# A change to a kernel

A Trainium2 kernel in raw Bass. Each change is traced through the code before it is run; then its result is given, and at the end why.

## The inputs

From the reference program:

~~~python
D_MODEL = 2048
BATCH = 1
SEQ = 256
DEPTH = 2
N_META = 16
HEAD_DIM = 64
SSM_WIDTH = D_MODEL // 2
SSM_GROUP = 16
SSM_GROUPS = SSM_WIDTH // SSM_GROUP
SSM_STATE = 64
FOX_WIDTH = D_MODEL // 4
FOX_HEADS = FOX_WIDTH // HEAD_DIM
DSA_WIDTH = D_MODEL - SSM_WIDTH - FOX_WIDTH
DSA_HEADS = DSA_WIDTH // HEAD_DIM
KV_RANK = D_MODEL // 16
IDX_HEADS = 16
IDX_DIM = 64
TOPK_MAX = 256
ROPE_THETA = 500000.0
ROT_DIM = HEAD_DIM // 4
D_FF = 11 * D_MODEL // 4
CONV_WIDTH = 3
Q_BLOCK = 128
LN_EPS = 1e-5
RMS_EPS = 1e-6
NEG_INF = -1e30
DT_MIN = 0.001
DT_MAX = 0.1
ALPHA = (2.0 * DEPTH) ** 0.25
BETA = (8.0 * DEPTH) ** -0.25
IN_SPLITS = (SSM_WIDTH, FOX_WIDTH, FOX_WIDTH, FOX_WIDTH, FOX_HEADS, DSA_WIDTH, KV_RANK,
             IDX_HEADS * IDX_DIM, IDX_DIM, IDX_HEADS)
IN_WIDTH = sum(IN_SPLITS)
SPLIT_POINTS = tuple(int(s) for s in np.cumsum(IN_SPLITS)[:-1])
GROUP_SPLIT_POINTS = (SSM_WIDTH, SSM_WIDTH + FOX_WIDTH)
kernel_name = 'hybrid_s5_fox_dsa_trunk'
~~~

The reference program's inputs, by name, type and shape:

~~~text
x: float32 [1, 256, 2048]
meta_tokens: float32 [16, 2048]
ln_in_g: float32 [2048]
ln_in_b: float32 [2048]
w_in: float32 [2, 2048, 4312]
ssm_lam_re: float32 [2, 64, 64]
ssm_lam_im: float32 [2, 64, 64]
ssm_log_dt: float32 [2, 64]
ssm_b_re: float32 [2, 64, 64, 16]
ssm_b_im: float32 [2, 64, 64, 16]
ssm_c_re: float32 [2, 64, 16, 64]
ssm_c_im: float32 [2, 64, 16, 64]
ssm_d: float32 [2, 1024]
ssm_glu_w: float32 [2, 1024, 1024]
ssm_glu_b: float32 [2, 1024]
fox_f_bias: float32 [2, 8]
kv_norm_g: float32 [2, 128]
w_kv_up: float32 [2, 128, 1024]
mix_norm_g: float32 [2, 2048]
w_out: float32 [2, 2048, 2048]
ln1_g: float32 [2, 2048]
ln1_b: float32 [2, 2048]
w_up: float32 [2, 2048, 11264]
conv_w: float32 [2, 3, 11264]
conv_b: float32 [2, 11264]
w_down: float32 [2, 5632, 2048]
ln2_g: float32 [2, 2048]
ln2_b: float32 [2, 2048]
~~~

## The kernel

This version passes the check below. Parts that the changes do not touch are left out, as marked.

~~~python
from contextlib import ExitStack
import concourse.bass as bass
import numpy as np
from concourse import mybir
F32 = mybir.dt.float32
F32R = mybir.dt.float32r
ALU = mybir.AluOpType
ACT = mybir.ActivationFunctionType
AX_X = mybir.AxisListType.X
P = 128
D_MODEL, SEQ, N_META, DEPTH = 2048, 256, 16, 2
NT = SEQ + N_META
HEAD = 64
# ... lines 14 to 18 left out
D_FF = 11 * D_MODEL // 4
ALPHA = (2.0 * DEPTH) ** 0.25
# ... lines 21 to 24 left out
SCALE = HEAD ** -0.5
TWO_PI_LOW = 6.283185
ROUND = 12582912.0
DT = D_MODEL // P
FT = D_FF // P
UT = SSM_W // P
ST = SSM_W // GROUP * STATE // P
MASK_T = 96
QT = [(s, min(MASK_T, NT - s)) for s in range(0, NT, MASK_T)]
NQ = len(QT)
KB = 4
SLOTS = 4
PHASES = {"in": (15, DT // KB, 1), "glu": (4, UT // KB, 4), "late": (2, DT // KB, 2), "gated": (8, UT // KB, 4),
# ... lines 38 to 42 left out
def first_block(layer, phase):
    names = list(PHASES)
    return layer * BLOCKS_PER_LAYER + sum(PHASES[n][0] * PHASES[n][1] for n in names[:names.index(phase)])
def first_group(layer, phase):
    names = list(PHASES)
    return layer * GROUPS_PER_LAYER + sum(PHASES[n][0] for n in names[:names.index(phase)])
def first_split(layer, phase):
    return layer * SPLIT_PER_LAYER + sum(PHASES[n][0] * PHASES[n][1] for n in SPLIT[:SPLIT.index(phase)])
def first_low(layer, phase):
    mine = ("in",) if phase == "in" else ("late", "gated", "fox", "out", "up", "down")
    size = {p: PHASES[p][0] * PHASES[p][1] for p in mine}
    return layer * sum(size.values()) + sum(size[p] for p in mine[:mine.index(phase)])
U0, CKV, FFIW, IQ0, FK0, FV0, FQ0, DQ0, IK, PADT = 0, 8, 9, 10, 18, 22, 26, 30, 34, 35
CH = 4
NJ = NT // CH
# ... lines 58 to 73 left out
CHUNKS = DT // 2
PIVOT = 3 * DT // 4
LAST_T0 = (N_META - 2, N_META)
UNITS = 2 * HEADS * NQ
S_BANKS = (4, 5, 3)
V_BANKS = (4, 5, 3, 0, 1, 7)
Y_BANKS = (2, 2, 2, 4, 5, 6)
# ... lines 81 to 92 left out
for _name, _cols in (("ln_in_g", DT), ("ln_in_b", DT), ("ln1_g", DEPTH * DT), ("ln1_b", DEPTH * DT),
                     ("ln2_g", DEPTH * DT), ("ln2_b", DEPTH * DT), ("mix_g", DEPTH * DT),
                     ("conv", DEPTH * FT * 8), ("glu_b", DEPTH * UT),
                     ("d_skip", DEPTH * UT), ("kv_g", DEPTH), ("f_bias", DEPTH),
                     ("lam_re", DEPTH * ST), ("lam_im", DEPTH * ST), ("log_dt", DEPTH * ST)):
# ... lines 98 to 102 left out
def hybrid_trunk(nc, x, stream, consts, params, ssm_b, ssm_c, w_kv, out):
    with ExitStack() as ctx:
# ... lines 105 to 108 left out
        def place(name, shape, dt=F32, at=None):
            size = 4 * int(np.prod(shape[1:]))
            where = cursor["at"] if at is None else at
            t = nc.alloc_sbuf_tensor_at(name, shape, dt, offset=where)
            if at is None:
                cursor["at"] += (size + 31) // 32 * 32
            return t, where + (size + 31) // 32 * 32
        h, _ = place("h", [P, DT, NT])
        x_lo, _ = place("x_lo", [P, DT, NT], F32R, at=base)
        raw, _ = place("raw", [P, SLOTS, KB, 2 * P])
        w_hi, _ = place("w_hi", [P, SLOTS, KB, 2 * P], F32R)
        par, _ = place("par", [P, PARAM_COLS])
        ones, _ = place("ones_p", [P, P])
        rstd, _ = place("rstd", [P, NT])
# ... lines 123 to 130 stand in the diff
        cpar, e = place("cpar", [P, 2, 8], at=e)
        w_lo, e = place("w_lo", [P, SLOTS, KB, 2 * P], F32R, at=e)
        w_lo_end = e
        hsum, _ = place("hsum", [P, 2, NT], at=ffn_end)
        assert e <= nc.sbuf_usable_end, (e, nc.sbuf_usable_end)
        end = nc.sbuf_usable_end
        sq_first, _ = place("sq_first", [P, DT, NT], at=high)
        sq_down, e = place("sq_down", [P, DT, NT], at=w_lo_end)
        assert e <= end, (e, end)
        proj, e = place("proj", [P, 36, NT], at=high)
        kv, e = place("kv", [P, 8, NT], at=e)
        y_lo = [place("gated_lo", [P, UT, NT], F32R, at=e)[0], place("attended_lo", [P, UT, NT], F32R, at=high)[0]]
        in_lo = [place("in_lo_a", [P, SLOTS // 2, KB, 2 * P], F32R, at=e)[0]]
        yssm, e = place("yssm", [P, UT, NT], at=e)
        gated_w = [place(f"gated_w{b}", [P, KB, 2 * P], F32R, at=a)[0] for b, a in enumerate(
            (high + 4 * NT * IQ0, high + 4 * NT * IQ0 + 4 * KB * 2 * P, high + 4 * NT * FV0, e))]
# ... lines 147 to 153 left out
        sq_out, _ = place("sq_out", [P, DT, NT], at=mixer_end)
# ... lines 155 to 166 left out
        y_at = (end - DT * NT * 4) // 32 * 32
        assert e <= y_at and w_lo_end <= y_at
        y_hi, e = place("y_hi", [P, DT, NT], F32R, at=y_at)
# ... lines 170 to 174 left out
        more_lo, e = place("in_lo_b", [P, SLOTS // 2, KB, 2 * P], F32R, at=e)
# ... lines 176 to 191 left out
        ps = ctx.enter_context(nc.psum_tensor("ps", [P, 8, 512], F32))
        def const(name, rows=P, cols=None):
            at, n = CONST[name]
            return cst[0:rows, at:at + (cols or n)]
        def rope_tile(r):
            if r < 9:
                return proj[:, IQ0 + r - 1 if r else IK, :]
            return kv[:, r - 9, :] if r < 13 else proj[:, DQ0 + r - 13, :]
# ... lines 200 to 205 left out
        def w_low(phase, slot):
            if phase == "in":
                return in_lo[slot // 2][:, slot % 2, :, :]
            return gated_w[slot][:, :, :] if phase in ("late", "gated", "fox", "out") else w_lo[:, slot, :, :]
        def rope_bank(r):
            return 2 if r >= 12 else 7
        def param(name, at, n=1, rows=P):
            o = PARAM[name][0] + at
            return par[0:rows, o:o + n]
        w_loaded = [sem(f"w_loaded{s}") for s in range(SLOTS)]
        block_used = sem("block_used")
        hi_made, in_lo_made, lo_made = sem("hi_made"), sem("in_lo_made"), sem("lo_made")
        psum_free = sem("psum_free")
# ... lines 219 to 224 left out
        h_made, xhi_made, xlo_made = sem("h_made"), sem("xhi_made"), sem("xlo_made")
        dt_made, freq_made, trig_made, c_made = (sem(n) for n in ("dt_made", "freq_made", "trig_made", "c_made"))
        turns_made, table_made, abs_made, zeroed = (sem(n) for n in ("turns_made", "table_made", "abs_made", "zeroed"))
# ... lines 228 to 243 left out
        yhi_made, ylo_made = sem("yhi_made"), sem("ylo_made")
# ... lines 245 to 250 left out
        def _(sp):
# ... lines 252 to 254 left out
            for b in range(SLOTS):
                sp.dma_start(raw[:, b, :, :], stream[b].rearrange("p (k m) -> p k m", k=KB)).then_inc(w_loaded[b], 16)
            for l in range(DEPTH):
                mixer, gates, ffn = (first_block(l, p) + SLOTS for p in ("in", "glu", "late"))
                end_at = min(first_block(l + 1, "in") + SLOTS, DEPTH * BLOCKS_PER_LAYER)
                for first, last, free, count in ((mixer, gates, in_lo_made, first_low(l, "in")),
                                                 (gates, ffn, block_used, gates - SLOTS),
                                                 (ffn, end_at, lo_made, first_low(l, "late"))):
                    with sp.Fori(0, (last - first) // SLOTS) as it:
                        for b in range(SLOTS):
                            src = stream[bass.ds(it * SLOTS + (first + b), 1), :, :].rearrange("a p (k m) -> p (a k) m", k=KB)
                            sp.wait_ge(free, it * SLOTS + (count + b + 1))
                            sp.dma_start(raw[:, b, :, :], src).then_inc(w_loaded[b], 16)
            for c in range(4):
                sp.wait_ge(h_made, CHUNKS * 2 * DEPTH + 2 * (c + 1))
# ... lines 270 to 272 left out
        def _(pool):
            nc.gpsimd.memset(ones[:, :], 1.0).then_inc(ones_made, 1)
            for l in range(DEPTH):
                if l:
                    pool.wait_ge(mean_made, 2 * l + 1)
                pool.dma_start(cst[:, :], consts).then_inc(mix_loaded, 16)
                pool.dma_start(wkv[:, :], w_kv[l]).then_inc(mix_loaded, 16)
                pool.dma_start(b_st[:, :, :, :, :], ssm_b[l]).then_inc(mix_loaded, 16)
                pool.dma_start(c_st[:, :, :, :, :], ssm_c[l]).then_inc(mix_loaded, 16)
# ... lines 282 to 290 stand in the diff
                with pe.Fori(0, groups // body) as it:
                    for g in range(body):
                        pe.wait_ge(psum_free, it * body + g0 + g + 1)
                        for b in range(blocks):
# ... lines 295 to 301 stand in the diff
                                mm = pe.matmul(ps[:, 4, 0:NT], ones[:, :], hsum[:, k, :], start=k == 0, stop=k == 1)
                            mm.then_inc(pivot_made, 1)
            def split_block(phase, slot, b, bank, tiles, rhs, ready=None, t0=0, part=range(KB)):
                lo_w = w_low(phase, slot)
                for kk in part:
                    k = b * KB + kk
                    if ready and k % 2 == 0:
                        pe.wait_ge(*ready(k))
                    hi, lo = (x[:, t0:NT] for x in rhs(k))
                    for j in range(2):
                        acc = ps[:, bank + j, t0:NT]
                        cols = slice(j * P, j * P + P)
                        pe.matmul(acc, lo_w[:, kk, cols], hi, start=k == 0, stop=False)
                        pe.matmul(acc, w_hi[:, slot, kk, cols], lo, start=False, stop=False)
# ... lines 316 to 321 stand in the diff
                for k in range(DT):
                    if k % 4 == 0:
                        pe.wait_ge(x_loaded[k // 4], 16)
                    mm = pe.matmul(ps[:, 4, 0:NT], ones[:, :], h[:, k, :], start=k == 0, stop=k == DT - 1)
                mm.then_inc(mean_made, 1)
                pe.wait_ge(sq_summed, 1)
                for k in range(2):
                    mm = pe.matmul(ps[:, 6, 0:NT], ones[:, :], sq_first[:, k, :], start=k == 0, stop=k == 1)
                mm.then_inc(var_made, 1)
            def layer_norm_sums(n):
                for g in range(PIVOT // 2, 8):
                    pe.wait_ge(centered, norm_base(n) + 4 + g - PIVOT // 2)
                    for k in range(2 * g, 2 * g + 2):
                        mm = pe.matmul(ps[:, 5, 0:NT], ones[:, :], h[:, k, :], start=k == PIVOT, stop=k == DT - 1)
                mm.then_inc(mean_made, 1)
                pe.wait_ge(sq_summed, n + 1)
                for k in range(4):
                    if k == 2:
                        pe.wait_ge(squared, norm_base(n) + 5)
                    tile = squares_of(n)[:, k if k < 2 else DT - 4 + k, :]
                    mm = pe.matmul(ps[:, 6, 0:NT], ones[:, :], tile, start=k == 0, stop=k == 3)
                mm.then_inc(var_made, 1)
            def decay_transposes(l, m):
# ... lines 345 to 347 left out
                for i in range(2 * CH):
                    mm = pe.transpose(ps[:, 4 + i // 4, i % 4 * P:i % 4 * P + P],
                                      abp[:, i // 2, i % 2, :, :].rearrange("p e q -> p (e q)"), const("ident"))
                mm.then_inc(abt_mm, 1)
            def chunk_kernel(l, m):
                pe.wait_ge(cap_made, l * UT + m + 1)
                pe.wait_ge(p_read, l * UT + m + 1)
                for c in range(2):
                    for e in range(4):
                        mm = pe.matmul(ps[32 * e:32 * e + 32, 6, 0:P], abp[:, CH - 1, c, e, :],
                                       cap[:, m % 2, c, e, 0:CH, :].rearrange("p k q -> p (k q)"), start=c == 0, stop=c == 1)
                mm.then_inc(k_mm, 1)
            def chunk_sums(l, m):
# ... lines 361 to 372 left out
                for c in range(2):
                    for s in range(CH):
                        for e in range(4):
                            rows = slice(32 * e, 32 * e + 32)
                            mm = pe.matmul(ps[:, 4 + e, c * NJ:c * NJ + NJ], abt[rows, s, c, :],
                                           proj[rows, U0 + m, s * NJ:s * NJ + NJ], start=s == 0, stop=s == CH - 1)
                mm.then_inc(p_made, 1)
            def chunk_outputs(l, m):
                pe.wait_ge(skip_made, l * UT + m + 1)
                pe.wait_ge(s_made, l * UT + m + 1)
                for k in range(CH):
                    pe.matmul(ps[:, 6, k * NJ:NT], kexp[:, k, :, :].rearrange("p e q -> p (e q)"),
                              proj[:, U0 + m, 0:(CH - k) * NJ], start=k == 0, stop=False)
                for r in range(CH):
                    for c in range(2):
                        for e in range(4):
                            mm = pe.matmul(ps[32 * e:32 * e + 32, 6, r * NJ + 1:r * NJ + NJ], cap[:, m % 2, c, e, r + 1, :],
                                           states[:, e, c, 0:NJ - 1], start=False, stop=r == CH - 1 and c == 1)
                mm.then_inc(y_mm, 1)
            def in_blocks(l, blocks):
                for n in blocks:
                    g, b = n // 4, n % 4
# ... lines 395 to 402 stand in the diff
                    r = ropes[half]
                    if r == 1:
                        pe.wait_ge(ckv_sd, l + 1)
                    elif r == 9:
                        pe.wait_ge(kv_made, 8 * (l + 1))
# ... lines 408 to 416 left out
                if half < len(kvs):
# ... lines 418 to 422 left out
                        pe.wait_ge(kv_made, l * 8 + t)
                    pe.matmul(ps[:, 7, 0:NT], wkv[:, t * P:(t + 1) * P], proj[:, PADT, :],
                              start=True, stop=True).then_inc(kv_mm, 1)
            def late_half(l, n):
                g, b = n // 8, n // 2 % 4
# ... lines 428 to 446 stand in the diff
                    pe.wait_ge(glu_sd, l + 1)
                pe.wait_ge(psum_free, first_group(l, "late") + (r - 13) // 2 + 1 + 2)
                pe.matmul(ps[:, rope_bank(r), 0:NT], const("perm"), rope_tile(r), start=True, stop=True).then_inc(rot_made, 1)
            def scores(l, n):
                kind, hd, q = n // (HEADS * NQ), n // NQ % HEADS, n % NQ
                qs, qn = QT[q]
                ke = qs + qn
                b = slice(64 * (hd % 2), 64 * (hd % 2) + 64)
# ... lines 455 to 457 left out
                if n == 2:
                    pe.wait_ge(psum_free, first_group(l, "late") + 2)
                if kind == 0:
                    pe.matmul(s, proj[b, FQ0 + hd // 2, qs:ke], proj[b, FK0 + hd // 2, 0:ke], start=True, stop=False)
                    pe.matmul(s, sel_r[:, HEADS + hd:HEADS + hd + 1].to_broadcast([P, qn]), cum[:, 0:ke],
                              start=False, stop=False)
                    mm = pe.matmul(s[:, qs:ke], ident_r[0:qn, 0:qn], causal_r[0:qn, 0:qn],
                                   start=False, stop=True)
                else:
                    pe.matmul(s, proj[b, DQ0 + hd // 2, qs:ke], kv[b, hd // 2, 0:ke], start=True, stop=False)
                    mm = pe.matmul(s, ident_r[0:qn, 0:qn], dsa_bias[0:qn, q, 0:ke], start=False, stop=True)
                mm.then_inc(score_made, 1)
            def prob_transposes(l, n):
# ... lines 471 to 475 left out
                for c in range(q + 1):
                    ks, kn = QT[c]
                    at = (q - c) * MASK_T
                    mm = pe.transpose(ps[0:kn, 6, at:at + qn], probs[0:qn, n % 3, ks:ks + kn], const("ident", qn, qn))
                mm.then_inc(ptr_made, 1)
            def weighted_values(l, n):
# ... lines 482 to 486 left out
                for c in range(q + 1):
                    ks, kn = QT[c]
                    mm = pe.matmul(ps[0:qn, 7, 0:HEAD], pt[0:kn, n % 2, q - c, 0:qn],
                                   v_tok[0:kn, kind, c, hd * HEAD:hd * HEAD + HEAD], start=c == 0, stop=c == q)
                mm.then_inc(o_made, 1)
            def transpose_values(l):
                for n in range(2 * NQ):
# ... lines 494 to 496 left out
                    for t in range(4):
                        src = proj[:, FV0 + t, ks:ks + kn] if n < NQ else kv[:, 4 + t, ks:ks + kn]
                        mm = pe.transpose(ps[0:kn, V_BANKS[n], t * P:t * P + P], src, const("ident"))
                    mm.then_inc(vt_made, 1)
            def index_scores(l, n):
                j, q = n // NQ, n % NQ
                qs, qn = QT[q]
                b = slice(64 * (j % 2), 64 * (j % 2) + 64)
                if n >= 4:
                    pe.wait_ge(idx_relu, l * 48 + n - 3)
                pe.matmul(ps[0:qn, 4 + n % 4, 0:qs + qn], proj[b, IQ0 + j // 2, qs:qs + qn],
                          proj[b, IK, 0:qs + qn], start=True, stop=True).then_inc(idx_mm, 1)
            def gate_half(l, i):
                g, n, part = i // 4, i // 2, i % 2
                if i % 4 == 0:
                    pe.wait_ge(psum_free, first_group(l, "glu") + g + 1)
                if part == 0:
                    pe.wait_ge(w_loaded[n % SLOTS], ((first_block(l, "glu") + n) // SLOTS + 1) * 16)
                for kk in range(2 * part, 2 * part + 2):
                    for j in range(2):
                        k = n % 2 * KB + kk
                        mm = pe.matmul(ps[:, 2 * (g % 2) + j, 0:NT], raw[:, n % SLOTS, kk, j * P:j * P + P],
                                       proj[:, U0 + k, :], start=k == 0, stop=k == UT - 1)
                if part:
                    mm.then_inc(block_used, 1)
            def output_transposes(l, kind, q):
# ... lines 523 to 527 left out
                for t in range(4):
                    mm = pe.transpose(ps[:, Y_BANKS[n], t * MASK_T:t * MASK_T + qn],
                                      y_tok[0:qn, kind, q, t * P:t * P + P], const("ident", qn, qn))
                mm.then_inc(yt_mm, 1)
            pe.wait_ge(ones_made, 1)
            first_norm_sums()
            for l in range(DEPTH):
# ... lines 535 to 540 stand in the diff
                    side_products(l, step, 0)
                    if step % 2 == 0:
                        in_blocks(l, blocks_at(step, 0) + blocks_at(step, 1))
                        if 1 <= m <= UT:
                            chunk_outputs(l, m - 1)
                        in_blocks(l, blocks_at(step, 2))
# ... lines 547 to 557 left out
                pe.wait_ge(psum_free, first_group(l, "in") + GROUPS_IN + 2)
                pe.wait_ge(y_read, UT * (l + 1))
                for q, (qs, qn) in enumerate(QT):
                    mm = pe.transpose(ps[0:qn, 6, 32 * q:32 * q + 24], proj[0:24, FFIW, qs:qs + qn], const("ident", 24, 24))
                mm.then_inc(iwt_made, 1)
# ... lines 563 to 575 left out
                for n in range(UNITS + 3):
# ... lines 577 to 583 left out
                    elif n < UNITS:
# ... lines 585 to 591 left out
                    if n == GATE_NORM:
                        pe.wait_ge(glu_summed, l + 1)
                        for j in range(2):
                            mm = pe.matmul(ps[:, 2, 0:NT], ones[:, :], gate_sq[:, 6 + j, :], start=j == 0, stop=j == 1)
                        mm.then_inc(glu_ms, 1)
                    if n in (FOX_NORM + 8, FOX_NORM + 10, FOX_NORM + 12):
                        output_transposes(l, 0, (n - FOX_NORM - 8) // 2)
                for n in range(4):
                    fox_block(l, n)
                for q in range(NQ):
# ... lines 602 to 613 stand in the diff
        def _(act):
            def cast(l, phase, n, loop=0):
                b = first_block(l, phase) + n
                slot = b % SLOTS
                act.wait_ge(w_loaded[slot], loop * (16 // SLOTS) + (b // SLOTS + 1) * 16)
                if b >= SLOTS:
                    act.wait_ge(block_used, loop + (b - SLOTS + 1))
                act.activation(w_hi[:, slot, :, :], raw[:, slot, :, :], ACT.Copy).then_inc(hi_made, 1)
            def layer_norm(n, gain, shift):
                if n == 0:
# ... lines 624 to 627 left out
                    act.activation(rstd[:, :], ps[:, 6, 0:NT], ACT.Sqrt, bias=LN_EPS, scale=1.0 / D_MODEL).then_inc(dev_made, 1)
# ... lines 629 to 632 left out
                for c in range(CHUNKS):
                    act.wait_ge(scaled, CHUNKS * n + c + 1)
                    for k in range(2 * c, 2 * c + 2):
                        last = act.activation(h[:, k, :], h[:, k, :], ACT.Identity, bias=param(shift[0], shift[1] + k),
                                              scale=param(gain[0], gain[1] + k))
                    last.then_inc(h_made, 1)
                    if n < 2 * DEPTH:
                        act.wait_ge(h_made, CHUNKS * n + c + 1)
                        act.activation(x_hi[:, 2 * c:2 * c + 2, :], h[:, 2 * c:2 * c + 2, :], ACT.Copy).then_inc(xhi_made, 1)
# ... lines 642 to 645 left out
            for n in range(SLOTS):
# ... lines 647 to 649 left out
            for l in range(DEPTH):
# ... lines 651 to 657 left out
                act.activation(flat[2], angle[:, :, :], ACT.Sin, scale=TWO_PI_LOW).then_inc(trig_made, 1)
                act.activation(flat[3], flat[1], ACT.Sin, bias=HALF_PI, scale=-TWO_PI_LOW).then_inc(trig_made, 1)
                def read_group(g):
                    act.wait_ge(block_used, first_block(l, "in") + 4 * (g + 1))
                    bank = 2 * (g % 2)
                    dst, src = proj[:, 2 * g:2 * g + 2, :], ps[:, bank:bank + 2, 0:NT]
                    if g < UT // 2:
                        dst = dst.rearrange("p m (r j) -> p m r j", r=CH)
                        src = src.rearrange("p m (j r) -> p m r j", r=CH)
# ... lines 667 to 672 stand in the diff
                    act.wait_ge(turns_made, n + 1)
                    if n:
                        act.wait_ge(s_made, n)
                    tr = turns[:, 0, :, :]
                    act.activation(turns[:, 1, :, :], tr, ACT.Abs).then_inc(abs_made, 1)
                    act.activation(table[:, 1, :, :], tr, ACT.Sin, scale=TWO_PI_LOW)
                    act.activation(table[:, 2, :, :], tr, ACT.Sin, scale=-TWO_PI_LOW)
                    act.activation(table[:, 3, :, :], tr, ACT.Sin, scale=TWO_PI_LOW)
                    act.wait_ge(abs_made, n + 1)
                    act.activation(table[:, 0, :, :], turns[:, 1, :, :], ACT.Sin, bias=HALF_PI, scale=-TWO_PI_LOW).then_inc(table_made, 1)
                def read_transposes(m):
                    act.wait_ge(abt_mm, l * UT + m + 1)
                    act.activation(abt[:, :, :, :].rearrange("p s c q -> p (s c q)").rearrange("p (b t) -> p b t", b=2), ps[:, 4:6, :],
                                   ACT.Copy).then_inc(abt_made, 1)
                def read_kernel(m):
                    act.wait_ge(k_mm, l * UT + m + 1)
                    for e in range(4):
                        rows = slice(32 * e, 32 * e + 32)
                        last = act.activation(kexp[rows, :, e, :], ps[rows, 6, 0:P].rearrange("p (k q) -> p k q", k=CH), ACT.Copy)
                    last.then_inc(kexp_made, 1)
                def read_outputs(m):
                    act.wait_ge(y_mm, l * UT + m + 1)
                    act.activation(proj[:, U0 + m, :].rearrange("p (j r) -> p r j", r=CH), ps[:, 6, 0:NT].rearrange("p (r j) -> p r j", r=CH),
                                   ACT.Copy).then_inc(y_read, 1)
# ... lines 697 to 700 left out
                for step in range(STEPS):
                    m = step // 2
                    if step == MS_STEP + 1:
                        act.wait_ge(ckv_ms, l + 1)
                        act.activation(rstd[:, :], ps[:, 7, 0:NT], ACT.Sqrt, bias=RMS_EPS, scale=1.0 / KV_RANK).then_inc(ckv_sd, 1)
# ... lines 706 to 711 left out
                    for i in range(4):
                        if i % 2 == 0 and kvs:
                            t = kvs[i // 2]
                            act.wait_ge(kv_mm, l * 8 + t + 1)
                            act.activation(kv[:, t, :], ps[:, 7, 0:NT], ACT.Copy).then_inc(kv_made, 1)
# ... lines 717 to 730 left out
                act.activation(proj[:, 0:UT, :], proj[:, 0:UT, :], ACT.Gelu_apprx_tanh).then_inc(gelu_made, 1)
                for n in range(6):
                    kn = QT[n % NQ][1]
                    act.wait_ge(vt_made, 6 * l + n + 1)
                    act.activation(v_tok[0:kn, n // NQ, n % NQ, :], ps[0:kn, V_BANKS[n], :], ACT.Copy).then_inc(v_made, 1)
                def gate_out(g):
                    if g < 4:
                        act.wait_ge(block_used, first_block(l, "glu") + 2 * (g + 1))
# ... lines 739 to 741 left out
                        sg.then_inc(psum_free, 1)
# ... lines 743 to 745 left out
                def half_cast(n):
                    if n % 2 == 0:
                        if n < GATED_FROM:
                            cast(l, "late", n // 2)
                        elif n < UNITS:
                            cast(l, "gated", (n - GATED_FROM) // 2)
                        else:
                            cast(l, "fox", (n - UNITS) // 2)
                for i in range(16):
                    for n in range(3 * i, 3 * i + 3):
# ... lines 756 to 759 left out
                        act.activation(relu[0:qn, n % 4, 0:qs + qn], ps[0:qn, 4 + n % 4, 0:qs + qn], ACT.Relu,
                                       scale=SCALE).then_inc(idx_relu, 1)
# ... lines 762 to 777 left out
                def output_deviations(kind):
                    act.wait_ge(ysq, 6 * l + NQ * (kind + 1))
                    for q in range(NQ):
                        n = NQ * kind + q
                        qn = QT[q][1]
                        act.activation(stat[0:qn, 4, n:n + 1], stat[0:qn, 3, n:n + 1], ACT.Sqrt, bias=RMS_EPS,
                                       scale=1.0 / 512).then_inc(ysd, 1)
                def high_part(c):
# ... lines 786 to 789 left out
                    src = yssm[:, 4 * c:4 * c + 4, :] if c < 2 else proj[:, 4 * c - 8:4 * c - 4, :]
                    act.activation(y_hi[:, 4 * c:4 * c + 4, :], src, ACT.Copy).then_inc(yhi_made, 1)
                for n in range(UNITS + 3):
                    if n < UNITS:
                        qs, qn = QT[n % NQ]
                        act.wait_ge(max_made, l * UNITS + n + 1)
                        if n >= 3:
                            act.wait_ge(ptr_made, l * UNITS + n - 2)
                        act.activation(probs[0:qn, n % 3, 0:qs + qn], ps[0:qn, S_BANKS[n % 3], 0:qs + qn], ACT.Exp,
                                       bias=stat[0:qn, 0, n % 4:n % 4 + 1],
                                       accum_out=stat[0:qn, 1, n % 4:n % 4 + 1]).then_inc(prob_made, 1)
# ... lines 801 to 807 stand in the diff
                        qn = QT[q][1]
                        act.wait_ge(ptr_made, l * UNITS + m + 1)
                        if m >= 2:
                            act.wait_ge(o_made, l * UNITS + m - 1)
                        act.activation(pt[0:MASK_T, m % 2, 0:q + 1, 0:qn],
                                       ps[0:MASK_T, 6, 0:NQ * MASK_T].rearrange("p (c t) -> p c t", c=NQ)[:, 0:q + 1, 0:qn],
                                       ACT.Copy).then_inc(pt_made, 1)
                    if n >= 3:
# ... lines 816 to 820 left out
                        act.activation(y_tok[0:qn, kind, q, hd * HEAD:(hd + 1) * HEAD], ps[0:qn, 7, 0:HEAD], ACT.Copy,
                                       scale=stat[0:qn, 2, m % 4:m % 4 + 1]).then_inc(o_read, 1)
                    if n == GATE_NORM + 2:
                        act.wait_ge(glu_ms, l + 1)
                        act.activation(rstd[:, :], ps[:, 2, 0:NT], ACT.Sqrt, bias=RMS_EPS, scale=1.0 / SSM_W).then_inc(glu_sd, 1)
# ... lines 826 to 847 left out
                layer_norm(ln, ("ln1_g", l * DT), ("ln1_b", l * DT))
                def convolve(g, odd, i=0):
                    n = FT * l + g
                    conv_at = PARAM["conv"][0] + n * 8
                    if isinstance(i, int):
                        src = par_t(conv_at + 8 * i)
                    else:
                        src = par[:, bass.ds(i * 8 + conv_at, 8)]
                    act.activation(cpar[:, odd, :], src, ACT.Copy).then_inc(cpar_made, 1)
                    act.wait_ge(cpar_made, i + n + 1)
                    act.wait_ge(block_used, i * 4 + (first_block(l, "up") + 4 * (g + 1)))
                    for j in range(2):
                        act.activation(conv[:, odd, j, :], ps[:, 2 * odd + j, 0:NT], ACT.Identity,
                                       bias=cpar[:, odd, j:j + 1], scale=cpar[:, odd, 2 + j:3 + j]).then_inc(conv_a, 1)
                    act.wait_ge(psum_free, i + (first_group(l, "up") + g + 3))
# ... lines 863 to 865 left out
                with act.Fori(0, FT - 2, 2) as i:
# ... lines 867 to 870 left out
                for n in range(4):
                    cast(l, "up", 4 * (FT - 1) + n)
                convolve(FT - 2, 0)
                for n in range(4):
                    cast(l, "down", n)
                convolve(FT - 1, 1)
                blocks = PHASES["down"][1]
# ... lines 878 to 886 left out
        def _(dve):
            steps = {"n": 0}
            def mark(ins):
                steps["n"] += 1
                ins.then_inc(dve_step, 1)
                return steps["n"]
            def after(n=None):
                dve.wait_ge(dve_step, steps["n"] if n is None else n)
            def spread(ap, n):
                return ap.unsqueeze(1).to_broadcast([ap.shape[0], n, ap.shape[1]])
            def low_part(l, phase, n, loop=0):
                b = first_block(l, phase) + n
                slot = b % SLOTS
                dve.wait_ge(hi_made, loop + (first_split(l, phase) + n + 1))
                dve.tensor_tensor(w_low(phase, slot), raw[:, slot, :, :], w_hi[:, slot, :, :].bitcast(F32),
                                  ALU.subtract).then_inc(in_lo_made if phase == "in" else lo_made, 1)
            def first_norm_stats():
                dve.wait_ge(mean_made, 1)
                for c in range(4):
                    h4 = h[:, 4 * c:4 * c + 4, :]
                    dve.scalar_tensor_tensor(out=h4, in0=spread(ps[:, 4, 0:NT], 4), scalar=-1.0 / D_MODEL, in1=h4,
                                             op0=ALU.mult, op1=ALU.add).then_inc(centered, 1)
                for c in range(1, 4):
# ... lines 910 to 912 left out
                    mark(dve.tensor_tensor(sq_first[:, 0:4, :], sq_first[:, 0:4, :], sq_first[:, 4 * c:4 * c + 4, :], ALU.add))
                after()
                dve.tensor_tensor(sq_first[:, 0:2, :], sq_first[:, 0:2, :], sq_first[:, 2:4, :], ALU.add).then_inc(sq_summed, 1)
            def take_pivot(n, c):
# ... lines 917 to 919 left out
                dve.scalar_tensor_tensor(out=h[:, t, :], in0=spread(ps[:, 4, 0:NT], t.stop - t.start), scalar=-1.0 / (P * PIVOT),
                                         in1=h[:, t, :], op0=ALU.mult, op1=ALU.add).then_inc(centered, 1)
            def fold_squares(n, c):
# ... lines 923 to 926 left out
                if c < 3:
                    mark(dve.tensor_tensor(sq[:, 0:4, :], sq[:, 0:4, :], sq[:, 4 * c:4 * c + 4, :], ALU.add))
                else:
                    mark(dve.tensor_tensor(sq[:, 0:2, :], sq[:, 0:2, :], sq[:, 2:4, :], ALU.add))
                    after()
                    dve.tensor_tensor(sq[:, 0:2, :], sq[:, 0:2, :], sq[:, PIVOT:PIVOT + 2, :], ALU.add).then_inc(sq_summed, 1)
            def layer_norm(n, low_parts=None):
                if n:
# ... lines 935 to 943 left out
                    def unshift(c):
                        h4 = h[:, 4 * c:4 * c + 4, :]
                        return mark(dve.tensor_tensor(h4, h4, spread(shift, 4), ALU.add))
# ... lines 947 to 958 left out
                for c in range(CHUNKS + 2):
                    if c < CHUNKS:
                        if n and c % 2 == 0:
                            after(unshifted[c // 2])
                        h2 = h[:, 2 * c:2 * c + 2, :]
                        dve.tensor_tensor(h2, h2, spread(rstd[:, :], 2), ALU.mult).then_inc(scaled, 1)
# ... lines 965 to 968 left out
                    if c >= 2 and n < 2 * DEPTH:
                        dve.wait_ge(xhi_made, CHUNKS * n + c - 1)
                        t = slice(2 * c - 4, 2 * c - 2)
                        dve.tensor_tensor(x_lo[:, t, :], h[:, t, :], x_hi[:, t, :].bitcast(F32),
                                          ALU.subtract).then_inc(xlo_made, 1)
            def residual(l, phase, g):
# ... lines 975 to 986 stand in the diff
                                                  op0=ALU.mult, op1=ALU.add))
                if g < PIVOT // 2 and phase not in ("gated", "fox"):
                    after()
                    n = PIVOT // 2 * (2 * l + (phase == "down")) + g
                    if g == 2:
                        dve.wait_ge(pivot_made, 2 * (2 * l + (phase == "down")) + 1)
                    if g == 0:
                        dve.tensor_copy(hsum[:, :, :], h2).then_inc(h_summed, 1)
                    else:
                        dve.wait_ge(h_summed, n)
                        dve.tensor_tensor(hsum[:, :, :], hsum[:, :, :], h2, ALU.add).then_inc(h_summed, 1)
            def turns_of(l, m):
# ... lines 999 to 1006 left out
                mark(dve.tensor_scalar(turns[:, 1, :, :], turns[:, 0, :, :], ROUND, ROUND, ALU.add, ALU.subtract))
# ... lines 1008 to 1022 left out
            def input_powers(l, m):
                n = l * UT + m
                dve.wait_ge(zeroed, 3 * (l + 1))
# ... lines 1026 to 1028 left out
                for half in range(2):
                    rows = slice(64 * half, 64 * half + 64)
# ... lines 1031 to 1042 left out
            def output_powers(l, m):
# ... lines 1044 to 1047 left out
                for half in range(2):
                    rows = slice(64 * half, 64 * half + 64)
                    last = dve.tensor_tensor(
                        cap[rows, m % 2, :, :, :, GROUP * half:GROUP * half + GROUP].rearrange("p c e k q -> p (c e) k q"),
                        terms[rows, 0, :, :, :], terms[rows, 1, :, :, :], ALU.add)
                last.then_inc(cap_made, 1)
            def kernel_skip(l, m):
                n = l * UT + m
                dve.wait_ge(kexp_made, n + 1)
                dve.scalar_tensor_tensor(out=kexp[:, 0, :, :], in0=const("ident").rearrange("p (e q) -> p e q", e=4),
                                         scalar=param("d_skip", n), in1=kexp[:, 0, :, :], op0=ALU.mult, op1=ALU.add).then_inc(skip_made, 1)
# ... lines 1059 to 1077 left out
            def make_states(l, m):
# ... lines 1079 to 1082 left out
                dve.tensor_tensor(states[:, :, :, :], t1, t2, ALU.add).then_inc(s_made, 1)
            dve.memset(rstd[:, :], 0.0).then_inc(psum_free, 2)
            dve.wait_ge(par_loaded, 16)
            layer_norm(0, (0, "in"))
            for l in range(DEPTH):
# ... lines 1088 to 1157 left out
                def rope(r):
# ... lines 1159 to 1162 left out
                    dve.tensor_tensor(rope_tile(r), rope_tile(r), side[:, 0, :], ALU.add).then_inc(roped, 1)
                def side_work(step, half):
# ... lines 1165 to 1169 left out
                    if step == MS_STEP and half == 0:
                        dve.wait_ge(psum_free, first_group(l, "in") + CKV // 2 + 1 + 2)
                        dve.tensor_tensor(side[:, 1, :], proj[:, CKV, :], proj[:, CKV, :], ALU.mult).then_inc(ckv_sq, 1)
# ... lines 1173 to 1236 left out
                def gate_apply(g):
                    dve.wait_ge(psum_free, first_group(l, "glu") + g + 3)
                    y2 = yssm[:, 2 * g:2 * g + 2, :]
                    dve.tensor_tensor(y2, y2, proj[:, U0 + 2 * g:U0 + 2 * g + 2, :], ALU.mult).then_inc(glu_made, 1)
# ... lines 1241 to 1248 left out
                for n in range(IDX_HEADS * NQ):
                    j, q = n // NQ, n % NQ
                    qs, qn = QT[q]
                    acc = work[0:qn, 0, q, 0:qs + qn]
                    src, wt = relu[0:qn, n % 4, 0:qs + qn], iw_tok[0:qn, q, 8 + j:9 + j]
                    dve.wait_ge(idx_relu, l * 48 + n + 1)
                    if j == 0:
                        dve.tensor_scalar(acc, src, wt, None, ALU.mult).then_inc(idx_used, 1)
                    else:
                        dve.wait_ge(idx_used, l * 48 + n - 2)
                        dve.scalar_tensor_tensor(out=acc, in0=src, scalar=wt, in1=acc, op0=ALU.mult,
                                                 op1=ALU.add).then_inc(idx_used, 1)
# ... lines 1261 to 1306 left out
                def low_y(c):
                    dve.wait_ge(yhi_made, 4 * l + c + 1)
                    src = yssm[:, 4 * c:4 * c + 4, :] if c < 2 else proj[:, 4 * c - 8:4 * c - 4, :]
                    dve.tensor_tensor(y_lo[c // 2][:, 4 * (c % 2):4 * (c % 2) + 4, :], src, y_hi[:, 4 * c:4 * c + 4, :].bitcast(F32),
                                      ALU.subtract).then_inc(ylo_made, 1)
                for n in range(UNITS + 2):
# ... lines 1313 to 1330 left out
                    if n == 1:
# ... lines 1332 to 1334 left out
                        dve.tensor_tensor(gate_sq[:, 6:8, :], gate_sq[:, 6:8, :], gate_sq[:, 4:6, :], ALU.add).then_inc(glu_summed, 1)
# ... lines 1336 to 1391 left out
                def convolve(g, odd, i=0):
# ... lines 1393 to 1405 left out
                    last.then_inc(psum_free, 1)
# ... lines 1407 to 1426 left out
                blocks = PHASES["down"][1]
# ... lines 1428 to 1446 left out
        at, n = CONST[name]
# ... lines 1448 to 1468 left out
    for part in (slice(0, HEADS), slice(32, 32 + HEADS)):
# ... lines 1470 to 1472 left out
def lay_out(i):
# ... lines 1474 to 1478 left out
        at = np.cumsum([0, 1024, 512, 512, 512, 8, 512, 128, 1024, 64, 16])
# ... lines 1480 to 1493 left out
    def tiles(a):
# ... lines 1495 to 1523 left out
~~~

## The check

Each version is built for the chip and then run in the instruction-level simulator with its race detector on. The run must end, and the outputs must be finite and agree with the reference within bounds. A version can fail by a data race, a semaphore race, a deadlock, NaN or inf, wrong values, a read of memory that it has not written, or a refusal by the build. The simulator fills memory that was never written with NaN and refuses most reads of bytes that still belong to an earlier tile.

## Change 1, to the kernel above

~~~diff
--- before.py
+++ after.py
@@ -123,8 +123,8 @@
         low = cursor["at"]
         x_hi, e = place("x_hi", [P, DT, NT], F32R, at=low)
         high = e
-        g_hi, e = place("g_hi", [P, FT, NT], F32R, at=high)
-        g_lo, ffn_end = place("g_lo", [P, FT, NT], F32R, at=e)
+        g_both, ffn_end = place("g_both", [P, 2, FT, NT], F32R, at=high)
+        g_hi, g_lo = g_both[:, 0, :, :], g_both[:, 1, :, :]
         conv, e = place("conv", [P, 2, 2, NT], at=ffn_end)
         gate, e = place("gate", [P, 2, NT], at=e)
         prod, e = place("prod", [P, 2, NT], at=e)
@@ -282,9 +282,14 @@
                 nc.gpsimd.memset(abp[:, :, :, :, :], 0.0).then_inc(zeroed, 1)
                 nc.gpsimd.memset(cap[:, :, :, :, :, :], 0.0).then_inc(zeroed, 1)
                 nc.gpsimd.memset(kexp[:, :, :, :], 0.0).then_inc(zeroed, 1)
+                if l == DEPTH - 1:
+                    nc.gpsimd.memset(proj[:, IQ0:IQ0 + 8, 0:LAST_T0[0]], 0.0).then_inc(zeroed, 1)
+                    nc.gpsimd.memset(proj[:, FQ0:FQ0 + 8, 0:LAST_T0[0]], 0.0).then_inc(zeroed, 1)
         @block.tensor
         def _(pe):
-            def products(l, phase, rhs, ready, t0=0):
+            def query_t0(l):
+                return LAST_T0[0] if l == DEPTH - 1 else 0
+            def products(l, phase, rhs, ready, t0=0, wide=None):
                 groups, blocks, body = PHASES[phase]
                 b0, g0 = first_block(l, phase), first_group(l, phase)
                 s0 = first_low(l, phase)
@@ -295,7 +300,10 @@
                             n = g * blocks + b
                             slot = (b0 + n) % SLOTS
                             pe.wait_ge(lo_made, it * (body * blocks) + (s0 + n + 1))
-                            split_block(phase, slot, b, 2 * (g % 2), blocks * KB, rhs, ready if g == 0 else None, t0)
+                            if wide:
+                                wide_block(phase, slot, b, 2 * (g % 2), blocks * KB, wide, ready if g == 0 else None, t0)
+                            else:
+                                split_block(phase, slot, b, 2 * (g % 2), blocks * KB, rhs, ready if g == 0 else None, t0)
                         if phase != "up" and g == 2:
                             pe.wait_ge(h_summed, it * body + (PIVOT // 2 * (2 * l + (phase == "down")) + 2))
                             for k in range(2):
@@ -316,6 +324,19 @@
                         mm = pe.matmul(acc, w_hi[:, slot, kk, cols], hi, start=False, stop=k == tiles - 1)
                 if KB - 1 in part:
                     mm.then_inc(block_used, 1)
+            def wide_block(phase, slot, b, bank, tiles, both, ready, t0):
+                lo_w, n = w_low(phase, slot), NT - t0
+                for kk in range(KB):
+                    k = b * KB + kk
+                    if ready and k % 2 == 0:
+                        pe.wait_ge(*ready(k))
+                    hi_lo = both(k)[:, :, t0:NT]
+                    for j in range(2):
+                        cols = slice(j * P, j * P + P)
+                        pe.matmul(ps[:, bank + j, 0:2 * n].rearrange("p (h t) -> p h t", h=2), w_hi[:, slot, kk, cols], hi_lo,
+                                  start=k == 0, stop=False)
+                        mm = pe.matmul(ps[:, bank + j, 0:n], lo_w[:, kk, cols], hi_lo[:, 0, :], start=False, stop=k == tiles - 1)
+                mm.then_inc(block_used, 1)
             def x_parts(k):
                 return x_hi[:, k, :], x_lo[:, k, :]
             def first_norm_sums():
@@ -395,8 +416,9 @@
                     if b == 0:
                         pe.wait_ge(psum_free, first_group(l, "in") + g + 1)
                     pe.wait_ge(in_lo_made, first_low(l, "in") + n + 1)
+                    query = IQ0 <= 2 * g < IQ0 + 8 or FQ0 <= 2 * g < FQ0 + 4
                     split_block("in", (first_block(l, "in") + n) % SLOTS, b, 2 * (g % 2), DT, x_parts,
-                                (lambda k: (xlo_made, CHUNKS * 2 * l + k // 2 + 1)) if g == 0 else None)
+                                (lambda k: (xlo_made, CHUNKS * 2 * l + k // 2 + 1)) if g == 0 else None, query_t0(l) if query else 0)
             def side_products(l, step, half):
                 ropes, kvs = ROPE_STEPS.get(step, ()), KV_STEPS.get(step, ())
                 if half < len(ropes):
@@ -428,19 +450,21 @@
                 if n % 8 == 0:
                     pe.wait_ge(psum_free, first_group(l, "late") + 2 * g + 1)
                 pe.wait_ge(lo_made, first_low(l, "late") + n // 2 + 1)
-                split_block("late", (first_block(l, "late") + n // 2) % SLOTS, b, 0, DT, x_parts, part=range(2 * (n % 2), 2 * (n % 2) + 2))
+                split_block("late", (first_block(l, "late") + n // 2) % SLOTS, b, 0, DT, x_parts, None, query_t0(l),
+                            range(2 * (n % 2), 2 * (n % 2) + 2))
             def gated_half(l, n):
                 g, b = n // 4, n // 2 % 2
                 if n % 4 == 0:
                     pe.wait_ge(psum_free, first_group(l, "gated") + g + 2)
                 pe.wait_ge(lo_made, first_low(l, "gated") + n // 2 + 1)
                 split_block("gated", (first_block(l, "gated") + n // 2) % SLOTS, b, 0, UT, lambda k: (y_hi[:, k, :], y_lo[0][:, k, :]),
-                            (lambda k: (ylo_made, 4 * l + k // 4 + 1)) if n < 4 else None, part=range(2 * (n % 2), 2 * (n % 2) + 2))
+                            (lambda k: (ylo_made, 4 * l + k // 4 + 1)) if n < 4 else None, query_t0(l),
+                            range(2 * (n % 2), 2 * (n % 2) + 2))
             def fox_block(l, n):
                 pe.wait_ge(psum_free, first_group(l, "fox") + n + (1 if n else 2))
                 pe.wait_ge(lo_made, first_low(l, "fox") + n + 1)
                 split_block("fox", (first_block(l, "fox") + n) % SLOTS, 0, 2 * (n % 2), KB, lambda k: (y_hi[:, UT + k, :], y_lo[1][:, k, :]),
-                            (lambda k: (ylo_made, 4 * l + 3)) if n == 0 else None)
+                            (lambda k: (ylo_made, 4 * l + 3)) if n == 0 else None, query_t0(l))
             def late_rope(l, r):
                 pe.wait_ge(roped, l * ROPES + r)
                 if r == 13:
@@ -535,6 +559,7 @@
                 ln = 2 * l + 1
                 in_blocks(l, range(4))
                 pe.wait_ge(mix_loaded, 64 * (l + 1))
+                pe.wait_ge(zeroed, 3 * (l + 1) + (2 if l == DEPTH - 1 else 0))
                 for step in range(STEPS):
                     m = step // 2
                     pe.wait_ge(psum_free, first_group(l, "in") + groups_before(step - 1) + 2)
@@ -602,12 +627,12 @@
                     output_transposes(l, 1, q)
                 for n in range(4, 8):
                     fox_block(l, n)
-                products(l, "out", lambda k: (y_hi[:, UT + KB + k, :], y_lo[1][:, KB + k, :]), lambda k: (ylo_made, 4 * l + 4))
+                products(l, "out", lambda k: (y_hi[:, UT + KB + k, :], y_lo[1][:, KB + k, :]), lambda k: (ylo_made, 4 * l + 4), query_t0(l))
                 pe.wait_ge(psum_free, first_group(l, "out") + 8 + 2)
                 layer_norm_sums(ln)
                 products(l, "up", x_parts, lambda k: (xlo_made, CHUNKS * ln + k // 2 + 1), LAST_T0[0] if l == DEPTH - 1 else 0)
                 products(l, "down", lambda k: (g_hi[:, k, :], g_lo[:, k, :]), lambda k: (g_made, FT * l + k + 2),
-                         LAST_T0[1] if l == DEPTH - 1 else 0)
+                         LAST_T0[1] if l == DEPTH - 1 else 0, (lambda k: g_both[:, :, k, :]) if l == DEPTH - 1 else None)
                 pe.wait_ge(psum_free, first_group(l, "down") + 8 + 2)
                 layer_norm_sums(ln + 1)
         @block.scalar
@@ -667,6 +692,8 @@
                     if 2 * g == CKV:
                         for half in range(2):
                             act.activation(proj[64 * half:64 * half + 64, IK, :], ps[64:P, bank + 1, 0:NT], ACT.Copy)
+                    if l == DEPTH - 1 and (IQ0 <= 2 * g < IQ0 + 8 or FQ0 <= 2 * g < FQ0 + 4):
+                        dst, src = dst[:, :, LAST_T0[0]:NT], src[:, :, LAST_T0[0]:NT]
                     act.activation(dst, src, ACT.Copy, scale=SCALE if FQ0 <= 2 * g < FQ0 + 4 else 1.0).then_inc(psum_free, 1)
                 def wave_table(m):
                     n = l * UT + m
@@ -801,7 +828,8 @@
                     if n in (7, 15):
                         g = n // 8
                         act.wait_ge(block_used, first_block(l, "late") + 4 * (g + 1))
-                        act.activation(proj[:, DQ0 + 2 * g:DQ0 + 2 * g + 2, :], ps[:, 0:2, 0:NT], ACT.Copy, scale=SCALE).then_inc(psum_free, 1)
+                        t = slice(LAST_T0[0] if l == DEPTH - 1 else 0, NT)
+                        act.activation(proj[:, DQ0 + 2 * g:DQ0 + 2 * g + 2, t], ps[:, 0:2, t], ACT.Copy, scale=SCALE).then_inc(psum_free, 1)
                     if 2 <= n < UNITS // 2 + 2:
                         m = n - 2
                         q = m % NQ
@@ -975,12 +1003,26 @@
                 blocks = PHASES[phase][1]
                 bank = 0 if phase == "gated" else 2 * (g % 2)
                 dve.wait_ge(block_used, first_block(l, phase) + blocks * (g + 1))
-                h2, acc = h[:, 2 * g:2 * g + 2, :], ps[:, bank:bank + 2, 0:NT]
+                t0 = LAST_T0[phase == "down"] if l == DEPTH - 1 else 0
+                h2, t = h[:, 2 * g:2 * g + 2, :], slice(t0, NT)
+                acc = ps[:, bank:bank + 2, t]
+                if t0 and phase in ("gated", "down"):
+                    mark(dve.tensor_scalar(h2[:, :, 0:t0], x_lo[:, 2 * g:2 * g + 2, 0:t0].bitcast(F32), ALPHA, None, ALU.mult))
+                    after()
                 if phase in ("fox", "out"):
-                    dve.tensor_tensor(h2, h2, acc, ALU.add).then_inc(psum_free, 1)
+                    dve.tensor_tensor(h2[:, :, t], h2[:, :, t], acc, ALU.add).then_inc(psum_free, 1)
                     dve.wait_ge(psum_free, first_group(l, phase) + g + 3)
+                elif phase == "down" and l == DEPTH - 1:
+                    n = NT - LAST_T0[1]
+                    mark(dve.scalar_tensor_tensor(out=h2[:, :, t], in0=x_lo[:, 2 * g:2 * g + 2, t].bitcast(F32), scalar=ALPHA,
+                                                  in1=ps[:, bank:bank + 2, 0:n], op0=ALU.mult, op1=ALU.add))
+                    after()
+                    dve.tensor_tensor(h2[:, :, t], h2[:, :, t], ps[:, bank:bank + 2, n:2 * n], ALU.add).then_inc(psum_free, 1)
+                    dve.wait_ge(psum_free, first_group(l, phase) + g + 3)
+                    mark(dve.scalar_tensor_tensor(out=h2, in0=x_hi[:, 2 * g:2 * g + 2, :].bitcast(F32), scalar=ALPHA, in1=h2,
+                                                  op0=ALU.mult, op1=ALU.add))
                 else:
-                    dve.scalar_tensor_tensor(out=h2, in0=x_lo[:, 2 * g:2 * g + 2, :].bitcast(F32), scalar=ALPHA,
+                    dve.scalar_tensor_tensor(out=h2[:, :, t], in0=x_lo[:, 2 * g:2 * g + 2, t].bitcast(F32), scalar=ALPHA,
                                              in1=acc, op0=ALU.mult, op1=ALU.add).then_inc(psum_free, 1)
                     dve.wait_ge(psum_free, first_group(l, phase) + g + 3)
                     mark(dve.scalar_tensor_tensor(out=h2, in0=x_hi[:, 2 * g:2 * g + 2, :].bitcast(F32), scalar=ALPHA, in1=h2,
~~~

### Trace

1. The hunks in order.
- `g_hi`, `g_lo` become halves of one tensor `g_both` [P, 2, FT, NT], F32R, at `high`.
- Pool: two memsets of `proj` on the last layer, tiles IQ0..IQ0+7 and FQ0..FQ0+7, columns 0:14, each `zeroed` +1.
- PE: `query_t0`; `products` gains `wide`; new `wide_block` on banks `bank + j`.
- `in_blocks`, `late_half`, `gated_half`, `fox_block`: `t0 = query_t0(l)`.
- PE: new `wait_ge(zeroed, ...)`.
- "out" gets `t0`; "down" on the last layer uses `wide`.
- ACT `read_group` and the DQ copy: columns 14:NT on the last layer.
- DVE `residual`: sliced columns, a `tensor_scalar` for 0:t0, a new "down" branch.

2. `g_both`. FT = 5632 / 128 = 44, NT = 272. One half is 44 × 272 × 4 = 47872 bytes, a multiple of 32, so `g_lo` starts where it did and `ffn_end` is `high` + 95744 as before. In `g_both[:, :, k, :]` the step between halves is 44 × 272 = 11968 elements. The Trainium skill, SBUF — State Buffer, states that a step of 32768 elements fails the 16-bit field; 11968 fits, and the step stays inside the row.

3. `wide_block`, l = 1, t0 = 16, n = 256. The first matmul writes `ps[:, bank + j, 0:512]`, exactly one bank of 512 fp32, with a moving operand of 2 × 256 = 512 columns. At k = 0, `start` clears the bank's bits and overwrites all 512 columns; the second matmul adds `lo_w × hi` on 0:256. At k = 43 the same two accumulate. Columns 0:256 hold w_hi·hi + lo_w·hi, columns 256:512 hold w_hi·lo, the three terms of `split_block`. `block_used` still rises once per block. The matmul that carries `stop` writes only 0:256; the `stop` itself has no effect on the data.

4. `residual`, "down", l = 1. `h2[:, :, 16:272]` gets ALPHA·x_lo + `ps[..., 0:256]`, then after `after()` adds `ps[..., 256:512]` and raises `psum_free` once. Each instruction has one PSUM input. Columns 0:16 get ALPHA·x_lo from the new `tensor_scalar`, fenced by `after()`. The full-width ALPHA·x_hi step follows `dve.wait_ge(psum_free, ... + g + 3)`, which covers the add. For "gated", t0 = 14 matches `gated_half`; for "fox" and "out" only 14:272 is added, matching the matmul columns. Those three read only columns their matmuls wrote.

5. `zeroed`, run by hand. Pool increments: l = 0 gives 1, 2, 3; l = 1 gives `abp` 4, `cap` 5, `kexp` 6, then the `proj` memsets 7 and 8. The new PE wait asks for 3 at l = 0 and 3·2 + 2 = 8 at l = 1, the final value, so every PE read of the zeroed columns in `side_products`, `scores` and `index_scores` follows both memsets.

6. Is the existing `dve.wait_ge(zeroed, 3 * (l + 1))` still exact? At l = 1 it asks for 6, while five increments 4..8 come from the Pool queue. Could 7 or 8 stand in for 6? The Trainium skill, GPSIMD Engine Reference, states that each core starts the next instruction only after its share of the previous one, and that an instruction completes when all eight cores are done. So the `proj` memsets cannot complete before the `kexp` memset, and the sixth increment belongs to `kexp`. The wait keeps its meaning.

7. The memsets as writers, l = 1. They stand after `pool.wait_ge(mean_made, 2 * l + 1)`, value 3. `mean_made` is 1 after the first norm, 2 after `layer_norm_sums(1)`, 3 after `layer_norm_sums(2)`, the end of layer 0. Which tensors share these bytes? `proj` is placed at `high`, as are `g_both`, `sq_first` and `attended_lo`. Tiles 10..17 and 26..33 of `proj` span bytes 10880..19584 and 28288..36992, inside `g_hi`. Its last readers are the layer 0 "down" matmuls, which precede the `mean_made` matmul on PE, and matmuls complete in program order per the Trainium skill, TensorE: Matmul & The Clock Gate. The DVE writers of `g_hi` precede those matmuls through `g_made`.

8. Does the variance sum after `mean_made` read these bytes? It reads `squares_of(2)`, whose definition is left out. `sq_down` is placed at `w_lo_end`, above `ffn_end` = `high` + 95744, far beyond 36992. `sq_first` at `high` serves only `first_norm_sums`. No printed overlap exists.

9. Memsets against ACT writes. `read_group` at l = 1 writes query groups g = 5..8 and g = 13, 14 on columns 14:272 only, and the DQ copy likewise; the memsets own 0:14. The byte ranges are disjoint: 56 bytes against offset 56 onward. FQ0..FQ0+7 = 26..33 includes DQ0 = 30..33, so the late tiles are zeroed too. FK, FV, IK and PADT are untouched and keep full width.

10. DVE `rope` reads and writes whole IQ and DQ tiles, columns 0:14 included. Its waits are left out; the rotation it combines comes from the PE matmul signalled by `rot_made`, issued after the PE wait for `zeroed` ≥ 8. Through that matmul the DVE access follows the memsets. Zero columns rotate to zero, finite.

11. Later reuse of those bytes. `gated_w0`, `gated_w1` lie at IQ0, 4096 bytes each, written by `low_part` in "late" and after, long behind PE progress past the value 8. The operand type is unchanged: `proj` is F32 and is already read as F32 by the matmuls.

12. Values. On the last layer tokens 0..13 get zero queries and no mixer output. CONV_WIDTH = 3 makes token 16 need tokens 14 and 15, and "up" already starts at 14. Keys, values and SSM inputs come from `x`, at full width. With a zero query, FOX rows keep the `cum` term and DSA rows keep the bias, so the softmax stays finite. Index scores for rows 0..13 are all zero; the selection lines are left out, and ties there touch only rows whose outputs are dropped. `h[:, :, 0:14]` is ALPHA·x, whose variance is non-zero, and LN_EPS guards the root. `hsum` still sums full width, all written.

13. `g_both` columns at l = 1: "down" reads 16:272, the range the old `split_block` read with `LAST_T0[1]`, under views of the new name written by the same `convolve` lines.

14. Weighing. No fault follows from the printed lines. The riskiest new accesses are the Pool memsets into `proj`, closed before by `pool.wait_ge(mean_made, 2 * l + 1)` and after by `pe.wait_ge(zeroed, 3 * (l + 1) + (2 if l == DEPTH - 1 else 0))`. Lesser risks are the wait for 6 on `zeroed` with later increments in flight, the tied index scores, and the three-dimensional F32R moving operand. The version is expected to pass.

Verdict before the run: it passes the check (chance of passing: 62 in 100).

### Result

The version passed the check.

## Why change 1 passed

A near version read memory that it had not written, or went out of bounds:

~~~text
RuntimeError: Attempt to read data for sbuf tensor h_49 (id: 6) accessed memory that's potentially conflicting with
  - x_lo_50 (line 112, 
~~~

From that version to this one:

~~~diff
--- before.py
+++ after.py
@@ -1004,6 +1004,10 @@
                 bank = 0 if phase == "gated" else 2 * (g % 2)
                 dve.wait_ge(block_used, first_block(l, phase) + blocks * (g + 1))
-                h2, t = h[:, 2 * g:2 * g + 2, :], slice(LAST_T0[phase == "down"] if l == DEPTH - 1 else 0, NT)
+                t0 = LAST_T0[phase == "down"] if l == DEPTH - 1 else 0
+                h2, t = h[:, 2 * g:2 * g + 2, :], slice(t0, NT)
                 acc = ps[:, bank:bank + 2, t]
+                if t0 and phase in ("gated", "down"):
+                    mark(dve.tensor_scalar(h2[:, :, 0:t0], x_lo[:, 2 * g:2 * g + 2, 0:t0].bitcast(F32), ALPHA, None, ALU.mult))
+                    after()
                 if phase in ("fox", "out"):
                     dve.tensor_tensor(h2[:, :, t], h2[:, :, t], acc, ALU.add).then_inc(psum_free, 1)
~~~

The weakest place is `residual` on the last layer. `x_lo` is placed `at=base`; the definition of `base` is left out, but the near version's message names `h` as conflicting with `x_lo`, so the two share bytes. Once `layer_norm` writes `x_lo[:, t, :]` from `h` minus `x_hi`, those bytes belong to `x_lo`.

The rule comes from the check and the message: bytes read as `h` must first be written again as `h`. Before the change, the first `scalar_tensor_tensor` in `residual` rewrote all 272 columns. The change narrows it to `h2[:, :, t]`, columns 14:272 for "gated" and 16:272 for "down", while the later step with `in1=h2` still reads every column.

In the near version columns 0:14 were still `x_lo`'s. The message does not name the instruction; it is likely that `in1=h2` read, at l = 1, "gated", g = 0. Here `dve.tensor_scalar(h2[:, :, 0:t0], x_lo[...], ALPHA, ...)` rewrites those columns as `h`, and `after()` orders it before the read. "fox" and "out" follow "gated" and need no such write.

On a chip the near version would likely have computed finite values for meta tokens that are dropped (not run).

The trace in hindsight. Step 4 decided it by recording, for "down" only, that the new `tensor_scalar` fills the leading columns before the full-width step, but it never noticed that `x_lo` and `h` share bytes, and step 14 ranked the Pool memsets as riskiest instead. The byte spans of steps 2 and 7 and the `zeroed` values 3, 6 and 8 recount correctly. Steps 8, 10, 12 and 13 rested on left-out lines: `squares_of`, the `rope` waits, the selection, the DVE `convolve` writes. The pass settles, for the build and simulator only, the wait for 6, the tied index scores and the three-dimensional F32R operand.

To carry over. When a change narrows the columns an instruction writes, check whether that tensor shares its address with another name (as with `at=base`), and whether any later full-width read meets columns last written under the other name.
